# A change to a kernel

A Trainium2 kernel in Tile. Each change is traced through the code before it is run; then its result is given, and at the end why.

## The inputs

From the reference program:

~~~python
D_MODEL = 1024
BATCH = 1
SEQ = 512
DEPTH = 2
CTX_LEN = 256
GRID_W = 64
N_DIR = 2
MIX_W = 512
N_BRANCH = 3
HG_HEADS = 4
HG_DK = 128
HG_DV = MIX_W // HG_HEADS
ML_HEADS = 4
ML_DV = MIX_W // ML_HEADS
ML_DQK = ML_DV // 2
LRU_W = MIX_W
LRU_BLOCKS = 8
LRU_BD = LRU_W // LRU_BLOCKS
LRU_C = 8.0
CONV_W = 4
CONV_LEFT = 2
FFN_HIDDEN = ((8 * D_MODEL // 3 + 255) // 256) * 256
CHUNK = 64
EPS = 1e-6
NEG_BIG = -1e30
LB_TINY = 1e-30
IN_SIZES = (
    HG_HEADS * HG_DK,
    HG_HEADS * HG_DV,
    HG_HEADS * HG_DV,
    N_DIR * HG_HEADS * HG_DK,
    ML_HEADS * ML_DQK,
    ML_HEADS * ML_DQK,
    ML_HEADS * ML_DV,
    ML_HEADS * ML_DV,
    N_DIR * ML_HEADS,
    N_DIR * ML_HEADS,
    LRU_W,
    LRU_W,
    N_BRANCH * D_MODEL,
)
N_IN = sum(IN_SIZES)
ML_FGATE_IDX = 9
N_MIX_PARTS = 12
kernel_name = 'hybrid_hgrn2_mlstm_rglru_dit_trunk'
~~~

The reference program's inputs, by name, type and shape:

~~~text
x: float32 [1, 512, 1024]
c: float32 [1, 1024]
ctx: float32 [1, 256, 1024]
c_ctx: float32 [1024]
w_ada: float32 [2, 1024, 6144]
b_ada: float32 [2, 6144]
ln1: float32 [2, 1024]
w_in: float32 [2, 1024, 8208]
b_in: float32 [2, 8208]
hg_lb_raw: float32 [2, 2, 512]
hg_norm: float32 [2, 512]
ml_norm: float32 [2, 512]
conv_w: float32 [2, 4, 512]
conv_b: float32 [2, 512]
lru_gate_w: float32 [2, 2, 2, 8, 64, 64]
lru_gate_b: float32 [2, 2, 2, 512]
lru_lambda: float32 [2, 2, 512]
w_branch: float32 [2, 3, 512, 1024]
w_out: float32 [2, 1024, 1024]
ln2: float32 [2, 1024]
w_ffn_in: float32 [2, 1024, 5632]
w_ffn_out: float32 [2, 2816, 1024]
final_norm: float32 [1024]
~~~

## The kernel

This version passes the check below. Parts that the changes do not touch are left out, as marked.

~~~python
from contextlib import ExitStack
from itertools import chain
import concourse.bass as bass
import concourse.tile as tile
from concourse import mybir
from concourse._compat import with_exitstack
F32 = mybir.dt.float32
F32R = mybir.dt.float32r
I32 = mybir.dt.int32
U8 = mybir.dt.uint8
AF = mybir.ActivationFunctionType
OP = mybir.AluOpType
AX = mybir.AxisListType
D = 1024
NK = 8
CTX = 256
LAT = 512
T = CTX + LAT
NCH = 6
GW = 64
GR = 8
FFN = 2816
HID_PARTS = ((0, 8), (8, 8), (16, 6))
EPS = 1e-6
LRU_C = 8.0
GELU_C = 0.7978845608028654
O_Q, O_V, O_G, O_F = 0, 512, 1024, 1536
O_MQ, O_MK, O_MV, O_MO = 2560, 2816, 3072, 3584
O_IG, O_LX, O_LY, O_GATE = 4096, 4112, 4624, 5136
ORD = ((0, 1, 2, 3, 4, 5), (1, 0, 5, 4, 3, 2))
LEVELS = (1, 2, 4, 8, 16, 32, 64)
BUFS = {
    "q": 2, "F": 4, "K": 4, "Q": 4, "ks": 3, "kt": 2, "sd": 2, "o": 2, "th": 2, "z": 1, "v": 6,
    "bh": 8, "hid": 17, "gt": 3, "ny": 4, "tok": 6, "aw": 12, "jk": 1, "zs": 4, "adar": 2, "xn": 8,
}
M_ORDER = (("v", T), ("z", T), ("o", T), ("kt", T), ("ks", 384), ("F", T), ("sd", T), ("th", T), ("q", T), ("K", T), ("Q", T))
HOIST = 4000
@with_exitstack
def trunk_kernel(ctx: ExitStack, tc: tile.TileContext, a: dict, out: bass.AP):
    nc = tc.nc
    PSUM = bass.MemoryType.PSUM
    const = ctx.enter_context(tc.tile_pool(name="const", bufs=1))
    hp = ctx.enter_context(tc.tile_pool(name="hp", bufs=16))
    wp = ctx.enter_context(tc.tile_pool(name="wp", bufs=2))
    sm = ctx.enter_context(tc.tile_pool(name="sm", bufs=4))
    pp = ctx.enter_context(tc.tile_pool(name="pp", bufs=4, space=PSUM))
    dr = ctx.enter_context(tc.tile_pool(name="dr", bufs=1, space=bass.MemoryType.DRAM))
    n_names = [0]
    hoist = [0]
    part = [""]
    def nm(p):
        n_names[0] += 1
        return f"{part[0]}{p}{n_names[0]}"
    pool = [None]
    def S(tag, n=T, dt=F32, p=128):
        return pool[0].tile([p, n], dt, tag=tag, name=nm(tag), bufs=BUFS[tag])
    def phase(name, order=()):
        st = ExitStack()
        pool[0] = st.enter_context(tc.tile_pool(name=name, bufs=1, reuse_waits="tile"))
        for tag, n in order:
            S(tag, n)
        return st
    def H():
        return hp.tile([128, T], F32R, tag="h", name=nm("h"))
    def small(n, tag, p=128, dt=F32, bufs=4):
        return sm.tile([p, n], dt, tag=tag, name=nm(tag), bufs=bufs)
    def acc(dt=F32):
        return pp.tile([128, 512], dt, tag="acc", name=nm("acc"))
    def mx(dt=F32):
        return pp.tile([128, 512], dt, tag="mx", name=nm("mx"), bufs=2)
    def pl(dt=F32):
        return pp.tile([128, 512], dt, tag="pl", name=nm("pl"), bufs=2)
    def dram(shape):
        n = nm("d")
        return dr.tile(shape, F32, tag=n, name=n)
    def raw(ap, off, dims):
        return bass.AP(tensor=ap.tensor, offset=ap.offset + off, ap=[ap.ap[0]] + [list(d) for d in dims])
    V, ACT, G, PE = nc.vector, nc.scalar, nc.gpsimd, nc.tensor
    def ld(o, i):
        nc.sync.dma_start(o, i)
    ii = const.tile([128, 128], I32, name="ii")
    jj = const.tile([128, 128], I32, name="jj")
    G.iota(ii, pattern=[[0, 128]], base=0, channel_multiplier=1)
    G.iota(jj, pattern=[[1, 128]], base=0, channel_multiplier=0)
    ident = const.tile([128, 128], F32, name="ident")
    V.tensor_tensor(ident, ii, jj, op=OP.is_equal)
    ones = const.tile([128, 1], F32, name="ones")
    V.memset(ones, 1.0)
    crow = const.tile([16, 128], F32, name="crow")
    ld(crow[0:8], a["c"].rearrange("b (k p) -> (b k) p", p=128))
    ld(crow[8:16], a["c_ctx"].rearrange("(k p) -> k p", p=128))
    stp = phase("stp")
    tokst, awt = [], {}
    def tok_load(j0, j1):
        for j in range(j0, j1):
            t = S("tok", D)
            ld(t, a["ctx"][0, j * 128:(j + 1) * 128] if j < 2 else a["x"][0, (j - 2) * 128:(j - 1) * 128])
            tokst.append(t)
    def ada_src(l, s, j):
        return a["w_ada"][l][s * 256:(s + 1) * 256, j * 512:(j + 1) * 512].rearrange("(k p) c -> p k c", p=128)
    def aw_load(j):
        awt[j] = []
        for s in range(4):
            w = S("aw", 1024).rearrange("p (k c) -> p k c", k=2)
            ld(w, ada_src(0, s, j))
            awt[j].append(w)
    def rows(ap):
        return ap.rearrange("(r p) -> r p", p=128)
# ... lines 109 to 111 left out
    for l in range(2):
# ... lines 113 to 121 left out
        if l == 0:
            specs[0] += [("lb", a["hg_lb_raw"].rearrange("l d (t p) -> (l d t) p", p=128), 16)]
        for i, sp_ in enumerate(specs):
            n = sum(s[2] for s in sp_)
            vt_ = const.tile([128, n], F32, name=f"vec{l}{i}")
            vtiles.append((sp_, vt_, n))
            r = 0
            for name, src, k in sp_:
                vec[l][name] = vt_[:, r:r + k]
                r += k
    def vec_dma(i):
        sp_, vt_, n = vtiles[i]
        st = small(128, "vst", bufs=2)
        r = 0
        for name, src, k in sp_:
            ld(st[r:r + k], src)
            r += k
        return st
    def vec_load(i, st=None):
        _, vt_, n = vtiles[i]
        st = st or vec_dma(i)
        ps = pl()
        PE.transpose(ps[:, :n], st[:n], ident[:n, :n])
        V.tensor_copy(vt_, ps[:, :n])
    ps = pl()
    PE.transpose(ps[:, :16], crow, ident[:16, :16])
    csb = const.tile([128, 16], F32, name="csb")
    V.tensor_copy(csb, ps[:, :16])
    csg = const.tile([128, 16], F32, name="csg")
    ACT.activation(csg, csb, AF.Sigmoid)
    V.tensor_tensor(csg, csg, csb, op=OP.mult)
    csk = const.tile([128, 8, 2], F32, name="csk")
    V.tensor_copy(csk, csg.rearrange("p (s k) -> p k s", s=2))
    vst0 = vec_dma(0)
    aw_load(0)
    aw_load(2)
    tok_load(0, 2)
    aw_load(1)
    tok_load(2, 6)
    mod = [const.tile([128, 48, 2], F32, name=f"mod{l}") for l in range(2)]
    def split_w(w, n, wh, wl):
        ACT.activation(wh[:, :n], w[:, :n], AF.Copy)
        V.tensor_tensor(wl[:, :n], w[:, :n], wh[:, :n].bitcast(F32), op=OP.subtract)
    WN = 1088
    def wtiles():
        w = wp.tile([128, WN], F32, tag="w", name=nm("w"), bufs=2)
        wh = wp.tile([128, WN], F32R, tag="wh", name=nm("wh"), bufs=3)
        wl = wp.tile([128, WN], F32R, tag="wl", name=nm("wl"), bufs=3)
        return w, wh, wl
    def wload(src, r0, nk, c0, ncol, extra=None):
        with tc.high_priority(hoist[0]):
            w, wh, wl = wtiles()
            cw = ncol + (extra[1] if extra else 0)
            n = nk * cw
            v = w[:, :n].rearrange("p (k c) -> p k c", k=nk)
            ld(v[:, :, :ncol], src[r0:r0 + nk * 128, c0:c0 + ncol].rearrange("(k p) c -> p k c", p=128))
            if extra:
                ld(v[:, :, ncol:], src[r0:r0 + nk * 128, extra[0]:extra[0] + extra[1]].rearrange("(k p) c -> p k c", p=128))
            split_w(w, n, wh, wl)
        return (wh[:, :n].rearrange("p (k c) -> p k c", k=nk), wl[:, :n].rearrange("p (k c) -> p k c", k=nk))
    def ada_bias(l, j, p2):
        b = vec[l]["b_ada"][:, 4 * j:4 * j + 4]
        V.tensor_tensor(mod[l][:, 4 * j:4 * j + 4, :], p2, b[:, :, None].to_broadcast([128, 4, 2]), op=OP.add)
    def ada_pe(j):
        ps = pl()
        for s in range(4):
            w = awt[j][s]
            for k in range(2):
                kk = 2 * s + k
                PE.matmul(ps[0:2, :], csk[:, kk, :], w[:, k, :], start=kk == 0, stop=kk == 7)
        with tc.high_priority(HOIST):
            rw = S("adar", 512, p=2)
            V.tensor_copy(rw, ps[0:2, :])
            p2 = pl()
            for i in range(4):
                PE.transpose(p2[:, 2 * i:2 * i + 2], rw[:, i * 128:(i + 1) * 128], ident[0:2, 0:2])
            ada_bias(0, j, p2[:, 0:8].rearrange("p (i s) -> p i s", s=2))
    def ada_acc(ac, kk, wv):
        for i in range(2):
            if kk == 0:
                V.tensor_scalar(ac[i], wv, csk[:, kk, i:i + 1], None, op0=OP.mult)
            else:
                V.scalar_tensor_tensor(ac[i], wv, csk[:, kk, i:i + 1], ac[i], op0=OP.mult, op1=OP.add)
    def ada_reduce(l, j, ac):
        p2 = pl()
        for i in range(4):
            for k in range(2):
                PE.matmul(p2[:, 2 * i + k:2 * i + k + 1], ac[k][:, i * 128:(i + 1) * 128], ones, start=True, stop=True)
        ada_bias(l, j, p2[:, 0:8].rearrange("p (i s) -> p i s", s=2))
    def ada_steps(l, js):
        for j in js:
            ac = None
            for s in range(4):
                was, part[0] = part[0], f"ada{l}_{j}_"
                w = wp.tile([128, WN], F32, tag="w", name=nm("w"), bufs=2)
                wv = w[:, :1024].rearrange("p (k c) -> p k c", k=2)
                with tc.high_priority(HOIST):
                    ld(wv, ada_src(l, s, j))
                if s == 0:
                    ac = [S("ny", 512), S("ny", 512)]
                for k in range(2):
                    ada_acc(ac, 2 * s + k, wv[:, k, :])
                if s == 3:
                    ada_reduce(l, j, ac)
                part[0] = was
                yield
    nsc = [[const.tile([128, 8, 2], F32, name=f"nsc{l}{i}") for i in range(2)] for l in range(2)]
    def norm_scale(l, i, m0, m1):
        part = (1, 4)[i]
        lnv = vec[l][("ln1", "ln2")[i]]
        V.scalar_tensor_tensor(nsc[l][i][:, m0:m1], mod[l][:, part * 8 + m0:part * 8 + m1, :], 1.0,
                               lnv[:, m0:m1, None].to_broadcast([128, m1 - m0, 2]), op0=OP.add, op1=OP.mult)
    def rsqrt(o, x, shape, scale, eps, tag):
# ... lines 235 to 237 left out
        def small(_, tg, dt=F32):
            t = sm.tile([128, n], dt, tag=tg, name=nm(tg))
            return t.rearrange("p (h c) -> p h c", h=shape[0]) if len(shape) > 1 else t
        h = small(n, tag + "h")
        V.tensor_scalar(h, x, scale, eps, op0=OP.mult, op1=OP.add)
        ti = small(n, tag + "i", dt=I32)
        V.tensor_scalar(ti, h.bitcast(I32), 1, None, op0=OP.logical_shift_right)
# ... lines 245 to 258 left out
        V.tensor_scalar(t, e, 2.0, None, op0=OP.add)
        V.reciprocal(t, t)
        V.tensor_tensor(e, e, t, op=OP.mult)
        y2 = small(n, tag + "v", bufs=1)
        V.tensor_tensor(y2, e, e, op=OP.mult)
# ... lines 264 to 267 left out
        V.scalar_tensor_tensor(p, p, 1.0, e, op0=OP.add, op1=OP.mult)
        V.tensor_scalar(o, p, 2.0, None, op0=OP.mult)
    class Stat:
        def __init__(self, n):
            self.n, self.sq = n, None
        def add(self, x):
            t = S("ny", 512)[:, :self.n]
            ACT.activation(t, x, AF.Square)
            if self.sq is None:
                self.sq = t
            else:
                V.tensor_tensor(self.sq, self.sq, t, op=OP.add)
        def bcast(self):
            nch = self.n // 128
            ps = mx()
            for c in range(nch):
                PE.matmul(ps[:, c:c + 1], self.sq[:, c * 128:(c + 1) * 128], ones, start=True, stop=True)
            rs = small(nch, "nrs")
            rsqrt(rs, ps[:, :nch], (nch,), 1.0 / D, EPS, "nr")
            pb = mx()
            for c in range(nch):
                PE.transpose(pb[:, c * 128:(c + 1) * 128], rs[:, c:c + 1].to_broadcast([128, 128]), ident)
            return pb
    def norm_mod(l, i, xs, st, segs, hv):
        n = st.n
        pb = st.bcast()
        shift = (0, 3)[i]
        for m in range(NK):
            y = S("ny", 512)[:, :n]
            V.tensor_tensor(y, xs[m], pb[:, :n], op=OP.mult)
            for o0, o1, s, view in segs:
# ... lines 299 to 306 left out
                V.tensor_tensor(lo, yv, hi.bitcast(F32), op=OP.subtract)
    def dense(w, ah, al, groups, nk=NK, ao=0):
        wh, wl = w
        for off, n in groups:
            ps = acc()
            i = 0
            for k in range(nk):
                for A, B in ((wh, ah), (wh, al), (wl, ah)):
                    PE.matmul(ps[:, :n], A[:, k, :], B[k][:, off - ao:off - ao + n], start=(i == 0), stop=(i == 3 * nk - 1))
                    i += 1
            yield ps[:, :n], off, n
    ALL = ((0, 512), (512, 256))
    HG3 = ((0, 384), (384, 384))
    LATG = ((256, 512),)
    xsp = [dram([128, T]) for m in range(NK)]
    sp8, nsp8 = [], []
    lb = const.tile([128, 2, 8], F32, name="lb")
    oml = const.tile([128, 2, 8], F32, name="oml")
    lbm = const.tile([128, 2, 8], F32, name="lbm")
    def late_consts():
        for i in range(1, len(vtiles)):
            vec_load(i)
        for l in range(2):
            nb = const.tile([128, 32], F32, name=f"negb{l}")
            V.tensor_scalar(nb, vec[l]["b_lo"], -1.0, None, op0=OP.mult)
            negb[l] = nb
            hb = const.tile([128, 64], F32, name=f"halfb{l}")
            V.tensor_scalar(hb[:, :32], vec[l]["b_lo"], 0.5, None, op0=OP.mult)
            V.tensor_scalar(hb[:, 32:], vec[l]["b_hi"], 0.5, None, op0=OP.mult)
            halfb[l] = hb
# ... lines 337 to 352 left out
    def sp_consts():
        for l in range(2):
# ... lines 355 to 359 left out
            s8 = const.tile([128, 8], F32, name=f"sp8{l}")
            V.tensor_tensor(s8, nl, l1, op=OP.add)
            V.tensor_scalar(s8, s8, LRU_C, None, op0=OP.mult)
            n8 = const.tile([128, 8], F32, name=f"nsp8{l}")
            V.tensor_scalar(n8, s8, -1.0, None, op0=OP.mult)
            sp8.append(s8)
            nsp8.append(n8)
    hh = [H() for _ in range(NK)]
    hl = [H() for _ in range(NK)]
    part[0] = "st_"
    trs = small(6, "trs", bufs=1)
    tss = small(6, "tss", bufs=1)
    GRP = ((0, 2, 1), (2, 6, 0))
    tp = {}
    def st_norm(g):
        g0, g1, _ = GRP[g]
        for c in range(g0, g1):
            junk = S("jk", D)
            ACT.activation(junk, tokst[c], AF.Square, accum_out=tss[:, c:c + 1])
        with tc.high_priority(HOIST):
            rsqrt(trs[:, g0:g1], tss[:, g0:g1], (g1 - g0,), 1.0 / D, EPS, "tr")
            for c in range(g0, g1):
                V.tensor_scalar(tokst[c], tokst[c], trs[:, c:c + 1], None, op0=OP.mult)
    def st_transpose(g, m0):
        c0, c1, _ = GRP[g]
        for m in range(m0, m0 + 4):
            if g == 0 and m % 2 == 0:
                pc = mx()
            tp[m, g] = acc() if g else pc[:, (m % 2) * 256:(m % 2 + 1) * 256]
            for c in range(c0, c1):
                PE.transpose(tp[m, g][:, (c - c0) * 128:(c - c0 + 1) * 128], tokst[c][:, m * 128:(m + 1) * 128], ident)
    def st_mod(g, m0):
        c0, c1, s_ = GRP[g]
        n = (c1 - c0) * 128
        for m in range(m0, m0 + 4):
            sl = slice(c0 * 128, c1 * 128)
            sc, sh = nsc[0][0][:, m, s_:s_ + 1], mod[0][:, m, s_:s_ + 1]
            ps = tp[m, g]
            z = S("zs", 512)[:, :n]
            ACT.activation(hh[m][:, sl], ps[:, :n], AF.Identity, scale=sc, bias=sh)
            if g == 0:
                ACT.activation(z, ps[:, :n], AF.Identity, scale=sc, bias=sh)
            else:
                V.tensor_scalar(z, ps[:, :n], sc, sh, op0=OP.mult, op1=OP.add)
            V.tensor_tensor(hl[m][:, sl], z, hh[m][:, sl].bitcast(F32), op=OP.subtract)
    vec_load(0, vst0)
    lb_consts()
    ada_pe(0)
    v0w = [wload(a["w_in"][0], kh * 512, 4, O_V, 256) for kh in range(2)]
    aw_load(3)
    st_norm(0)
    ada_pe(2)
    norm_scale(0, 0, 0, 4)
    st_transpose(0, 0)
    st_mod(0, 0)
    ada_pe(1)
    st_norm(1)
    st_transpose(1, 0)
    st_mod(1, 0)
    ada_pe(3)
    with tc.high_priority(HOIST):
        norm_scale(0, 0, 4, 8)
    for g in range(2):
        st_transpose(g, 4)
        with tc.high_priority(HOIST if g == 0 else 0):
            st_mod(g, 4)
    stp.close()
    mlmask = const.tile([128, 2, 128], F32, name="mlmask")
    V.tensor_tensor(mlmask[:, 0], ii, jj, op=OP.is_le)
    V.tensor_tensor(mlmask[:, 1], ii, jj, op=OP.is_ge)
    V.tensor_scalar(mlmask, mlmask, 1.0, 1e30, op0=OP.subtract, op1=OP.mult)
    xr = const.tile([128, 128], I32, name="xr")
    V.tensor_tensor(xr, ii, jj, op=OP.bitwise_xor)
    lmask = {}
    for c in LEVELS:
        lt = small(128, "lt", bufs=2)
        V.tensor_scalar(lt, xr, float(2 * c), None, op0=OP.is_lt)
        lmask[c] = const.tile([128, 128], U8, name=f"lm{c}")
        V.scalar_tensor_tensor(lmask[c], xr, float(c), lt, op0=OP.is_ge, op1=OP.mult)
    rst = const.tile([64, T], F32, name="rst")
    G.memset(rst, 1.0)
    G.memset(rst[0:32].rearrange("p (c t) -> p c t", t=128)[:, :, 0:1], 0.0)
    G.memset(rst[32:64].rearrange("p (c t) -> p c t", t=128)[:, :, 127:128], 0.0)
    Pm = [[const.tile([128, 3, 128], F32, name=f"P{i}{g}") for g in range(2)] for i in range(2)]
    for i in range(2):
        for g in range(2):
            G.memset(Pm[i][g], 0.0)
    def bcol(l, c0):
        if c0 < 4096:
            return vec[l]["b_lo"][:, c0 // 128:c0 // 128 + 1]
        i = (c0 - 4112) // 128
        return vec[l]["b_hi"][:, i:i + 1]
    def nbcol(l, c0):
        return negb[l][:, c0 // 128:c0 // 128 + 1]
    def hbcol(l, c0):
        i = c0 // 128 if c0 < 4096 else 32 + (c0 - 4112) // 128
        return halfb[l][:, i:i + 1]
    qs = (nc.sync, nc.scalar)
    def layer(l, hh, hl):
        out_ch = range(NCH) if l == 0 else range(2, NCH)
        t0 = 0 if l == 0 else 256
        OG = ALL if l == 0 else LATG
        OT = slice(t0, T)
        no = T - t0
        c0_, nco = out_ch[0], len(out_ch)
        w_in = a["w_in"][l]
        def proj(c0, groups):
            w = wload(w_in, 0, NK, c0, 128)
            yield from dense(w, hh, hl, groups)
        def proj_tok(c0, ncol, extra, cb, ws=None):
            if ws is None:
                ws = [wload(w_in, kh * 512, 4, c0, ncol, extra) for kh in range(2)]
            n = ncol + (extra[1] if extra else 0)
            for c in range(NCH):
                ps = acc()
                i = 0
                for k in range(NK):
                    wh, wl = ws[k // 4]
                    for A, B in ((hh, wh), (hl, wh), (hh, wl)):
                        PE.matmul(ps[:, :n], A[k][:, c * 128:(c + 1) * 128], B[:, k % 4, :], start=(i == 0),
                                  stop=(i == 23))
                        i += 1
                cb(c, ps)
        vb = small(512, "vb", bufs=1)
        ld(vb, bass.AP(tensor=a["b_in"].tensor, offset=a["b_in"][l, O_V:O_V + 512].offset, ap=[[0, 128], [1, 512]]))
        vbm = small(528, "vbm", bufs=1)
        ld(vbm[:, :512], bass.AP(tensor=a["b_in"].tensor, offset=a["b_in"][l, O_MV:O_MV + 512].offset, ap=[[0, 128], [1, 512]]))
        ld(vbm[:, 512:], bass.AP(tensor=a["b_in"].tensor, offset=a["b_in"][l, O_IG:O_IG + 16].offset, ap=[[0, 128], [1, 16]]))
        mpool = phase(f"M{l}", M_ORDER)
        vt = [[S("v").rearrange("p (c v) -> p c v", c=3) for g in range(2)] for hf in range(2)]
        def v_half(hf):
            part[0] = f"L{l}v{hf}_"
            def cb(c, ps):
                V.tensor_tensor(vt[hf][c // 3][:, c % 3, :], ps[:, :256], vb[:, hf * 256:(hf + 1) * 256], op=OP.add)
            proj_tok(O_V + hf * 256, 256, None, cb, v0w if l == 0 and hf == 0 else None)
        def vhg(c, h):
            return vt[h // 2][c // 3][:, c % 3, (h % 2) * 128:(h % 2 + 1) * 128]
        za = [dram([128, T]) for _ in range(4)]
        zb = [dram([128, T]) for _ in range(4)]
        zc = [dram([128, T]) for _ in range(4)]
        def head_norm_out(os_, nw, gts, zs, tagp, zt="z"):
            k = len(os_)
            red = small(k * 6, tagp + "red", bufs=2).rearrange("p (h c) -> p h c", h=k)
            for i, o in enumerate(os_):
                sq = S(zt)
                ov = o.rearrange("p (c v) -> p c v", c=NCH)[:, c0_:]
                sv = sq.rearrange("p (c v) -> p c v", c=NCH)[:, c0_:]
                ACT.activation(sv, ov, AF.Square)
                V.tensor_reduce(red[:, i, c0_:], sv, axis=AX.X, op=OP.add)
            rs = small(k * 6, tagp + "rs", bufs=2).rearrange("p (h c) -> p h c", h=k)
            rsqrt(rs[:, :, c0_:], red[:, :, c0_:], (k, nco), 1.0 / 128, EPS, tagp)
            for i, o in enumerate(os_):
                ov = o.rearrange("p (c v) -> p c v", c=NCH)[:, c0_:]
                V.tensor_tensor(ov, ov, rs[:, i, c0_:, None].to_broadcast([128, nco, 128]), op=OP.mult)
                z = S(zt)
                for off, n in OG:
                    ps = mx()
                    for c in range(off // 128, (off + n) // 128):
                        PE.transpose(ps[:, c * 128 - off:(c + 1) * 128 - off], o[:, c * 128:(c + 1) * 128], ident)
                    V.scalar_tensor_tensor(z[:, off:off + n], ps[:, :n], nw(i), gts[i][:, off:off + n], op0=OP.mult, op1=OP.mult)
                ld(zs[i][:, OT], z[:, OT])
        def hgrn(h):
            part[0] = f"L{l}hg{h}_"
            P = Pm[h % 2]
            q = S("q")
            gt = S("th")
            def silu_proj(dst, col):
                for ps, off, n in proj(col, OG):
                    sl = dst[:, off:off + n]
                    ACT.activation(sl, ps, AF.Sigmoid, bias=bcol(l, col))
                    V.scalar_tensor_tensor(sl, ps, bcol(l, col), sl, op0=OP.add, op1=OP.mult)
            silu_proj(q, O_Q + h * 128)
            F = [S("F").rearrange("p (d t) -> p d t", d=2) for g in range(2)]
            K = [S("K").rearrange("p (d t) -> p d t", d=2) for g in range(2)]
            for d in range(2):
                col = O_F + d * 512 + h * 128
                om, lm = oml[:, l, d * 4 + h:d * 4 + h + 1], lbm[:, l, d * 4 + h:d * 4 + h + 1]
                for ps, off, n in proj(col, HG3):
# ... lines 538 to 541 left out
                    V.tensor_scalar(K[g][:, d], K[g][:, d], om, None, op0=OP.mult)
            silu_proj(gt, O_G + h * 128)
            rng = []
            for g in range(2):
                lc = [c - 3 * g for c in out_ch if c // 3 == g]
                rng.append((lc[0], lc[-1] + 1))
            Q = []
            dps = pl()
            for g in range(2):
                a0, a1 = rng[g]
                s_, e_ = a0 * 128, a1 * 128
                ks = S("ks", 384)
                V.tensor_tensor(ks[:, s_:e_], K[g][:, 0, s_:e_], K[g][:, 1, s_:e_], op=OP.add)
                V.tensor_tensor(ks[:, s_:e_], ks[:, s_:e_], q[:, g * 384 + s_:g * 384 + e_], op=OP.mult)
                for c in range(a0, a1):
                    PE.matmul(dps[:, 3 * g + c:3 * g + c + 1], ks[:, c * 128:(c + 1) * 128], ones, start=True, stop=True)
                Qg = S("Q").rearrange("p (d t) -> p d t", d=2)
                V.tensor_tensor(Qg[:, :, s_:e_], F[g][:, :, s_:e_],
# ... lines 560 to 564 left out
            def comp(X, c, a0, a1):
                n = (a1 - a0) * 128
                dims = [[2 * c, n // (2 * c)], [384 + c, 2]] + ([[1, c]] if c > 1 else [])
                return raw(X[:, 0, 0:1], a0 * 128, dims)
            for c in LEVELS:
                for g in range(2):
                    a0, a1 = rng[g]
                    n = (a1 - a0) * 128
                    ks = S("ks", 384)
                    dims = [[2 * c, n // (2 * c)], [c, 2]] + ([[1, c]] if c > 1 else [])
                    ACT.activation(raw(ks[:, 0:1], a0 * 128, dims), comp(K[g], c, a0, a1), AF.Copy)
                    pv = pl()
                    for j in range(a0, a1):
                        PE.matmul(pv[:, j * 128:(j + 1) * 128], ks[:, j * 128:(j + 1) * 128], comp(Q[g], c, j, j + 1),
                                  start=True, stop=True)
                    V.copy_predicated(P[g][:, a0:a1], lmask[c][:, None, :].to_broadcast([128, a1 - a0, 128]),
# ... lines 581 to 591 left out
            for d in range(2):
                kt = S("kt").rearrange("p (c k) -> p c k", c=NCH)
                need = sorted(ORD[d][:-1])
                for g in range(2):
# ... lines 596 to 606 left out
                    for r0, r1 in runs:
                        ACT.activation(kt[:, r0:r1], ps[:, (r0 - 3 * g) * 128:(r1 - 3 * g) * 128].rearrange("p (c k) -> p c k", k=128), AF.Copy)
                sd = S("sd").rearrange("p (c k) -> p c k", c=NCH)
                us = {}
                for i0 in (0, 4):
                    ups = mx()
                    for i in range(i0, min(i0 + 4, 5)):
                        c = ORD[d][i]
                        us[i] = ups[:, (i - i0) * 128:(i - i0 + 1) * 128]
                        PE.matmul(us[i], kt[:, c], vhg(c, h), start=True, stop=True)
                for i in range(5):
                    c = ORD[d][i]
                    if i == 0:
                        V.tensor_copy(sd[:, 0], us[0])
                    else:
                        tcol = F[c // 3][:, 1 - d, c % 3:c % 3 + 1]
                        V.scalar_tensor_tensor(sd[:, i], sd[:, i - 1], tcol, us[i], op0=OP.mult, op1=OP.add)
                st.append(sd)
            o = S("o")
            for g in range(2):
                a0, a1 = rng[g]
                ps = mx()
                for j in range(a0, a1):
# ... lines 630 to 632 left out
                    PE.matmul(po, P[g][:, j], vhg(c, h), start=True, stop=not prev)
                    for i, (d, ix) in enumerate(prev):
                        PE.matmul(po, Q[g][:, 1 - d, j * 128:(j + 1) * 128], st[d][:, ix], start=False, stop=i == len(prev) - 1)
                for j in range(a0, a1):
                    c = 3 * g + j
                    V.scalar_tensor_tensor(o[:, c * 128:(c + 1) * 128], vhg(c, h), dcol[:, c:c + 1],
                                           ps[:, j * 128:(j + 1) * 128], op0=OP.mult, op1=OP.add)
            head_norm_out([o], lambda i: vec[l]["hgn"][:, h:h + 1], [gt], [za[h]], "hn")
        for hf in range(2):
            v_half(hf)
            if l == 0 and hf == 0:
                late_consts()
            hgrn(2 * hf)
            hoist[0] = HOIST
            hgrn(2 * hf + 1)
            if l == 0 and hf == 0:
                sp_consts()
        gw = a["lru_gate_w"][l]
        def lru(i):
# ... lines 652 to 658 left out
            for s0, s1 in ((0, CTX), (CTX, T)):
                for j, dlt in ((0, -2), (1, -1), (3, 1)):
                    o0, o1 = s0 + max(0, -dlt), s1 - max(0, dlt)
                    V.scalar_tensor_tensor(xc[:, o0:o1], x[:, o0 + dlt:o1 + dlt], cw(j), xc[:, o0:o1], op0=OP.mult, op1=OP.add)
            wg = S("th", 512).rearrange("p (z c) -> p z c", z=4)
            G.memset(wg, 0.0)
            for b in range(2):
# ... lines 666 to 668 left out
            for d in range(2):
# ... lines 670 to 678 left out
                ACT.activation(s_r, s_r, AF.Tanh, scale=sp8[l][:, d * 4 + i:d * 4 + i + 1])
                a2 = S("kt")
                V.tensor_tensor(a2, av, av, op=OP.mult)
                V.scalar_tensor_tensor(s_r, a2, 1.0, s_r, op0=OP.add, op1=OP.mult)
# ... lines 683 to 698 left out
            V.tensor_tensor(t2[:, OT], t2[:, OT], y[:, OT], op=OP.mult)
            ACT.activation(th[:, OT], t2[:, OT], AF.Tanh, scale=GELU_C)
            V.scalar_tensor_tensor(y[:, OT], th[:, OT], 1.0, y[:, OT], op0=OP.add, op1=OP.mult)
            V.tensor_tensor(hs[0][:, OT], hs[0][:, OT], hs[1][:, OT], op=OP.add)
            V.scalar_tensor_tensor(y[:, OT], y[:, OT], 0.5, hs[0][:, OT], op0=OP.mult, op1=OP.mult)
# ... lines 704 to 707 left out
        mv = [S("v", 516).rearrange("p (h v) -> p h v", v=129)[:, :4] for c in range(NCH)]
        Gi = S("ks", NCH * 64).rearrange("p (c r) -> p c r", c=NCH)
        Gf = S("ks", NCH * 64).rearrange("p (c r) -> p c r", c=NCH)
        G.memset(Gi, 0.0)
        G.memset(Gf, 0.0)
        fpre = small(48, "fpre", bufs=1)
        for hf in range(2):
            def cb(c, ps, hf=hf):
                V.tensor_tensor(mv[c][:, 2 * hf:2 * hf + 2, 0:128], ps[:, :256].rearrange("p (h v) -> p h v", h=2),
                                vbm[:, hf * 256:(hf + 1) * 256].rearrange("p (h v) -> p h v", h=2), op=OP.add)
                if hf == 1:
                    V.tensor_tensor(Gi[:, c].rearrange("p (d x) -> p d x", d=2)[:, :, 0:4],
                                    ps[:, 256:264].rearrange("p (d x) -> p d x", d=2),
                                    vbm[:, 512:520].rearrange("p (d x) -> p d x", d=2), op=OP.add)
                    V.tensor_tensor(fpre[:, c * 8:c * 8 + 8], ps[:, 264:272], vbm[:, 520:528], op=OP.add)
            proj_tok(O_MV + hf * 256, 256, (O_IG, 16) if hf else None, cb)
        for c in range(NCH):
            G.memset(mv[c][:, :, 128:129], 1.0)
        l1 = small(48, "lsl", bufs=1)
        log1p_exp_neg_abs(l1, fpre, 48, "ls")
        V.tensor_scalar(fpre, fpre, 0.0, None, op0=OP.min)
# ... lines 729 to 750 left out
        V.tensor_tensor(Ri, Ri, b_, op=OP.subtract)
        V.tensor_tensor(b_, b_, m_, op=OP.subtract)
# ... lines 753 to 777 left out
        def mlstm(p):
# ... lines 779 to 782 left out
            for ps, off, n in proj(O_MK + p * 128, ALL):
                ACT.activation(kp[:, off:off + n], ps, AF.Identity, bias=bcol(l, O_MK + p * 128))
            ths = [S("th"), S("th")]
            for i in range(2):
                col = O_MO + (2 * p + i) * 128
                for ps, off, n in proj(col, OG):
                    ACT.activation(ths[i][:, off:off + n], ps, AF.Tanh, scale=0.5, bias=hbcol(l, col))
                V.tensor_scalar(ths[i][:, OT], ths[i][:, OT], 0.5, 0.5, op0=OP.mult, op1=OP.add)
            kt = S("kt")
            for g in range(2):
                ps = mx()
                for c in range(3):
                    PE.transpose(ps[:, c * 128:(c + 1) * 128], kp[:, (3 * g + c) * 128:(3 * g + c + 1) * 128], ident)
                ACT.activation(kt[:, g * 384:(g + 1) * 384], ps[:, :384], AF.Copy)
            wb, cst = [], []
            kws = []
            for d in range(2):
                kw = S("K")
                V.tensor_tensor(kw.rearrange("p (c h k) -> p c h k", c=NCH, h=2), kt.rearrange("p (c h k) -> p c h k", c=NCH, h=2),
                                cW[:, :, 32 * d + 2 * p:32 * d + 2 * p + 2, None].to_broadcast([128, NCH, 2, 64]), op=OP.mult)
                kws.append(kw)
            for d in range(2):
# ... lines 805 to 810 left out
                kw = kws[d]
                cs = S("F" if p == 0 else "sd", 645).rearrange("p (c v) -> p c v", v=129)[:, :5]
                us = {}
                for i0 in (0, 3):
# ... lines 815 to 843 left out
                    ps = pl()
                    PE.matmul(ps[:, 0:128], kp[64 * b:64 * b + 64, c * 128:(c + 1) * 128],
                              qp[64 * b:64 * b + 64, c * 128:(c + 1) * 128], start=True, stop=True)
                    pu, uu = [t[:, :512].rearrange("p (d h t) -> p d h t", d=2, h=2)[:, :, b, :] for t in (pt, ub)]
                    V.tensor_tensor(pu, ps[:, None, 0:128].to_broadcast([128, 2, 128]), uu, op=OP.mult)
                for b in range(2):
                    po = mx()
                    for d in range(2):
                        ix = ORD[d].index(c) - 1
                        pv = po[:, d * 129:(d + 1) * 129]
                        k = 2 * d + b
                        PE.matmul(pv, pt[:, k * 128:(k + 1) * 128], mv[c][:, 2 * p + b, :], start=True, stop=ix < 0)
                        if ix >= 0:
                            PE.matmul(pv, wb[d][64 * b:64 * b + 64, c * 128:(c + 1) * 128],
                                      cst[d][64 * b:64 * b + 64, ix, :], start=False, stop=True)
                    rd = small(2, "mrd", bufs=4)
                    ACT.activation(rd, po[:, 0:258].rearrange("p (d v) -> p d v", v=129)[:, :, 128], AF.Abs)
                    V.tensor_tensor(rd, rd, cE[:, c].rearrange("p (d x) -> p d x", d=2)[:, :, 2 * p + b], op=OP.max)
                    V.reciprocal(rd, rd)
                    o = hsl[b][:, c * 128:(c + 1) * 128]
                    ACT.activation(o, po[:, 0:128], AF.Identity, scale=rd[:, 0:1])
                    V.scalar_tensor_tensor(o, po[:, 129:257], rd[:, 1:2], o, op0=OP.mult, op1=OP.add)
            head_norm_out(hsl, lambda i: vec[l]["mln"][:, 2 * p + i:2 * p + i + 1], ths, zb[2 * p:2 * p + 2], "mn", "K")
        for p in range(2):
            mlstm(p)
        mpool.close()
        bpool = phase(f"B{l}")
        XO = t0
        def B(tag, dt=F32):
            return S(tag, no, dt)
        def gate(br, m, gt):
            col = O_GATE + br * D + m * 128
            for ps, off, n in proj(col, OG):
                ACT.activation(gt[:, off - XO:off - XO + n], ps, AF.Tanh, scale=0.5, bias=hbcol(l, col))
            return gt
        filler = iter(())
        if l == 0:
            filler = ada_steps(0, range(4, 10))
        part[0] = f"L{l}br0_"
        mg = [gate(0, m, B("hid")) for m in range(NK)]
        mh, mlo = [], []
        for n_, (br, zs) in enumerate(((0, za), (2, zc), (1, zb))):
            part[0] = f"L{l}br{br}_"
            bh, bl = [], []
            for i in range(4):
                z = B("gt")
                ld(z, zs[i][:, OT])
                zh, zl = B("bh", F32R), B("bh", F32R)
                ACT.activation(zh, z, AF.Copy)
                V.tensor_tensor(zl, z, zh.bitcast(F32), op=OP.subtract)
                bh.append(zh)
                bl.append(zl)
            gts = [gate(br, m, B("gt")) for m in range(2)] if n_ else []
            for m in range(NK):
                w = wload(a["w_branch"][l, br], 0, 4, m * 128, 128)
                gt = gts.pop(0) if n_ else mg[m]
                for ps, off, n in dense(w, bh, bl, OG, nk=4, ao=XO):
                    sl = slice(off - XO, off - XO + n)
                    V.scalar_tensor_tensor(gt[:, sl], gt[:, sl], 1.0, ps, op0=OP.add, op1=OP.mult)
                    if n_:
                        V.tensor_tensor(mg[m][:, sl], mg[m][:, sl], gt[:, sl], op=OP.add)
                if n_ == 2:
                    h_, l_ = B("hid", F32R), B("hid", F32R)
                    ACT.activation(h_, mg[m], AF.Copy, scale=0.5)
                    V.scalar_tensor_tensor(l_, mg[m], 0.5, h_.bitcast(F32), op0=OP.mult, op1=OP.subtract)
                    mh.append(h_)
                    mlo.append(l_)
                    mg[m] = None
                next(filler, None)
                if n_ and m + 2 < NK:
                    gts.append(gate(br, m + 2, B("gt")))
        for _ in filler:
            pass
        part[0] = f"L{l}out_"
        GA = (0, 512) if l == 0 else (256, 256)
        GB = (512, 256)
        xs = []
        for m in range(NK):
            x = B("bh")
            if l == 0:
                tk = B("gt").rearrange("p (c t) -> p c t", t=128)
                ld(tk[:, 0:2], a["ctx"][0, :, m * 128:(m + 1) * 128].rearrange("(c p) d -> p c d", p=128))
                ld(tk[:, 2:6], a["x"][0, :, m * 128:(m + 1) * 128].rearrange("(c p) d -> p c d", p=128))
# ... lines 927 to 933 left out
            xs.append(x)
        xn = xs if l == 0 else [S("xn", 512) for _ in range(NK)]
        h2h = [H() for _ in range(NK)]
        h2l = [H() for _ in range(NK)]
        def segs(off, n):
            return [(o, e, 1 if o < CTX else 0) for o, e in ((off, min(off + n, CTX)), (max(off, CTX), off + n)) if o < e]
        def resid(m, part, ps, off, n):
            for o, e, s_ in segs(off, n):
                xv = xn[m][:, o - XO:e - XO]
                V.scalar_tensor_tensor(xv, ps[:, o - off:e - off], mod[l][:, part * 8 + m, s_:s_ + 1], xv, op0=OP.mult, op1=OP.add)
        if l == 0:
            norm_scale(0, 1, 0, 8)
        for off, n in (GA, GB):
            st = Stat(n)
            for m in range(NK):
                w = wload(a["w_out"][l], 0, NK, m * 128, 128)
                for ps, _, _ in dense(w, mh, mlo, ((off, n),), ao=XO):
                    if l == 0:
                        resid(m, 2, ps, off, n)
                    else:
                        c_ = (off - 256) // GR
                        xv = xs[m].rearrange("p (r c) -> p c r", c=GW)[:, c_:c_ + n // GR, :]
                        V.scalar_tensor_tensor(xn[m][:, off - 256:off - 256 + n].rearrange("p (c r) -> p c r", r=GR),
                                               ps.rearrange("p (c r) -> p c r", r=GR), mod[l][:, 16 + m, 0:1], xv, op0=OP.mult, op1=OP.add)
                st.add(xn[m][:, off - XO:off - XO + n])
            norm_mod(l, 1, [x[:, off - XO:off - XO + n] for x in xn], st, [(o - off, e - off, s_, None) for o, e, s_ in segs(off, n)],
                     lambda m, o, e: (h2h[m][:, off + o:off + e], h2l[m][:, off + o:off + e]))
        w_fi, w_fo = a["w_ffn_in"][l], a["w_ffn_out"][l]
        if l == 0:
            filler = chain(ada_steps(0, (10, 11)), ada_steps(1, range(12)))
        hid = {}
        def ffn_in(j, up, w, groups):
            if not up:
                hid[j] = [B("gt"), None, None]
            elif hid[j][1] is None:
                hid[j][1:] = B("hid", F32R), B("hid", F32R)
            gt, zh, zl = hid[j]
            for ps, off, n in dense(w, h2h, h2l, groups):
                sl = slice(off - XO, off - XO + n)
                if not up:
                    ACT.activation(gt[:, sl], ps, AF.Sigmoid)
                    V.tensor_tensor(gt[:, sl], gt[:, sl], ps, op=OP.mult)
                else:
                    V.tensor_tensor(gt[:, sl], gt[:, sl], ps, op=OP.mult)
                    ACT.activation(zh[:, sl], gt[:, sl], AF.Copy)
                    V.tensor_tensor(zl[:, sl], gt[:, sl], zh[:, sl].bitcast(F32), op=OP.subtract)
        def wffn(j, up):
            return wload(w_fi, 0, NK, up * FFN + j * 128, 128)
        for pi, (j0, nj) in enumerate(HID_PARTS):
            part[0] = f"L{l}ffn{pi}_"
            units = [(j, up) for j in range(j0, j0 + nj) for up in range(2)]
            if pi == 0:
                ws = [wffn(*u) for u in units[:3]]
                for g in (GA, GB):
                    for u, w in zip(units[:3], ws):
                        if g is GB and not u[1]:
                            gt = hid[u[0]][0]
                            for ps, off, n in dense(w, h2h, h2l, (g,)):
                                sl = slice(off - XO, off - XO + n)
                                ACT.activation(gt[:, sl], ps, AF.Sigmoid)
                                V.tensor_tensor(gt[:, sl], gt[:, sl], ps, op=OP.mult)
                        else:
                            ffn_in(*u, w, (g,))
                units = units[3:]
            for j, up in units:
                for _ in range(1 + up):
                    next(filler, None)
                ffn_in(j, up, wffn(j, up), OG)
            dh = [hid[j][1] for j in range(j0, j0 + nj)]
            dl = [hid[j][2] for j in range(j0, j0 + nj)]
            if pi < 2:
                for m in range(NK):
                    w = wload(w_fo, j0 * 128, nj, m * 128, 128)
                    for ps, off, n in dense(w, dh, dl, OG, nk=nj, ao=XO):
# ... lines 1008 to 1010 left out
        if l == 0:
            norm_scale(1, 0, 0, 8)
            norm_scale(1, 1, 0, 8)
            nh, nl = [H() for _ in range(NK)], [H() for _ in range(NK)]
        else:
            nh = nl = None
            fnb = [B("bh") for _ in range(2)]
            for hf in range(2):
                ld(fnb[hf], bass.AP(tensor=a["final_norm"].tensor, offset=a["final_norm"][hf * 512:hf * 512 + 1].offset, ap=[[0, 128], [1, 512]]))
        for off, n in (GA, GB):
            if l == 0:
                st = Stat(n)
            else:
                tkp = [[t() for _ in range(2)] for t in (mx, pl)]
            for m in range(NK):
                w = wload(w_fo, j0 * 128, nj, m * 128, 128)
                for ps, _, _ in dense(w, dh, dl, ((off, n),), nk=nj, ao=XO):
                    resid(m, 5, ps, off, n)
                xv = xn[m][:, off - XO:off - XO + n]
                if l == 0:
                    st.add(xv)
# ... lines 1032 to 1034 left out
            if l == 0:
                def hv(m, o, e):
                    if off + o < CTX:
                        return nh[m][:, off + o:off + e], nl[m][:, off + o:off + e]
                    r0, r1 = (off + o - CTX) // GW, (off + e - CTX) // GW
                    return [t[m][:, CTX:T].rearrange("p (c r) -> p r c", r=GR)[:, r0:r1, :] for t in (nh, nl)]
                norm_mod(1, 0, [x[:, off:off + n] for x in xn], st,
                         [(o - off, e - off, s_, (lambda y: y.rearrange("p (r c) -> p r c", c=GW)) if o >= CTX else None)
                          for o, e, s_ in segs(off, n)], hv)
                if off + n == T:
                    for m in range(NK):
                        ld(xsp[m][:, CTX:T], xn[m][:, CTX:T])
            else:
                for c in range(2):
                    ss = small(2, "fss")
                    for hf in range(2):
                        junk = S("ny", 512)
                        ACT.activation(junk, tkp[c][hf], AF.Square, accum_out=ss[:, hf:hf + 1])
                    s1 = small(1, "fs1")
                    V.tensor_tensor(s1, ss[:, 0:1], ss[:, 1:2], op=OP.add)
                    rs = small(1, "frs")
                    rsqrt(rs, s1, (1,), 1.0 / D, EPS, "fr")
                    cb_ = (off - 256) // GR + 16 * c
                    for hf in range(2):
                        o = B("bh")
                        V.scalar_tensor_tensor(o, tkp[c][hf], rs[:, 0:1], fnb[hf], op0=OP.mult, op1=OP.mult)
                        qs[hf].dma_start(out[0].rearrange("(r c) d -> c r d", c=GW)[cb_:cb_ + 16, :, hf * 512:(hf + 1) * 512], o)
        bpool.close()
        return nh, nl
    nh = layer(0, hh, hl)
    layer(1, nh[0], nh[1])
_INS = ['x', 'c', 'ctx', 'c_ctx', 'w_ada', 'b_ada', 'ln1', 'w_in', 'b_in', 'hg_lb_raw', 'hg_norm', 'ml_norm',
        'conv_w', 'conv_b', 'lru_gate_w', 'lru_gate_b', 'lru_lambda', 'w_branch', 'w_out', 'ln2',
        'w_ffn_in', 'w_ffn_out', 'final_norm']
_OUTS = [((1, 512, 1024), 'float32')]
def kernel(**inputs):
# ... lines 1071 to 1077 left out
    for name in _INS:
        v = _np.ascontiguousarray(inputs[name])
        arrays[f"in_{name}_dram"] = v
        args[name] = nc.dram_tensor(f"in_{name}_dram", v.shape, _mybir.dt.from_np(v.dtype), kind="ExternalInput").ap()
    outs = []
    for i, (shape, dtype) in enumerate(_OUTS):
        dt = _mybir.dt.from_np(_np.dtype(dtype))
        outs.append(nc.dram_tensor(f"out_{i}_dram", shape, dt, kind="ExternalOutput").ap())
# ... lines 1086 to 1090 left out
~~~

## The check

Each version is built for the chip and then run in the instruction-level simulator with its race detector on. The run must end, and the outputs must be finite and agree with the reference within bounds. A version can fail by a data race, a semaphore race, a deadlock, NaN or inf, wrong values, a read of memory that it has not written, or a refusal by the build. The simulator fills memory that was never written with NaN and refuses most reads of bytes that still belong to an earlier tile. Tile gives a tile its slot at its first write; tiles of one tag take their slots in the order in which the code first writes them, while other ready work may be reordered; a deadlock over slots is found when the kernel is built.

## Change 1, to the kernel above

~~~diff
--- before.py
+++ after.py
@@ -30,10 +30,10 @@
 ORD = ((0, 1, 2, 3, 4, 5), (1, 0, 5, 4, 3, 2))
 LEVELS = (1, 2, 4, 8, 16, 32, 64)
 BUFS = {
-    "q": 2, "F": 4, "K": 4, "Q": 4, "ks": 3, "kt": 2, "sd": 2, "o": 2, "th": 2, "z": 1, "v": 6,
-    "bh": 8, "hid": 17, "gt": 3, "ny": 4, "tok": 6, "aw": 12, "jk": 1, "zs": 4, "adar": 2, "xn": 8,
+    "q": 2, "F": 4, "K": 4, "Q": 3, "ks": 3, "kt": 2, "sd": 2, "o": 2, "th": 2, "z": 1, "v": 6,
+    "bh": 8, "hid": 14, "gt": 2, "ny": 4, "tok": 6, "aw": 10, "jk": 1, "zs": 4, "adar": 2, "xn": 8,
 }
-M_ORDER = (("v", T), ("z", T), ("o", T), ("kt", T), ("ks", 384), ("F", T), ("sd", T), ("th", T), ("q", T), ("K", T), ("Q", T))
+M_ORDER = (("v", 516), ("z", T), ("o", T), ("kt", T), ("ks", 384), ("F", T), ("sd", T), ("th", T), ("q", T), ("K", T), ("Q", T))
 HOIST = 4000
 @with_exitstack
 def trunk_kernel(ctx: ExitStack, tc: tile.TileContext, a: dict, out: bass.AP):
@@ -158,6 +158,7 @@
     tok_load(0, 2)
     aw_load(1)
     tok_load(2, 6)
+    extra = [const.tile([128, T], F32, name=f"extra{i}") for i in range(3)]
     mod = [const.tile([128, 48, 2], F32, name=f"mod{l}") for l in range(2)]
     def split_w(w, n, wh, wl):
         ACT.activation(wh[:, :n], w[:, :n], AF.Copy)
@@ -486,14 +487,14 @@
         ld(vbm[:, :512], bass.AP(tensor=a["b_in"].tensor, offset=a["b_in"][l, O_MV:O_MV + 512].offset, ap=[[0, 128], [1, 512]]))
         ld(vbm[:, 512:], bass.AP(tensor=a["b_in"].tensor, offset=a["b_in"][l, O_IG:O_IG + 16].offset, ap=[[0, 128], [1, 16]]))
         mpool = phase(f"M{l}", M_ORDER)
-        vt = [[S("v").rearrange("p (c v) -> p c v", c=3) for g in range(2)] for hf in range(2)]
+        vt = [[S("v", 516)[:, :512].rearrange("p (c v) -> p c v", c=2) for g in range(3)] for hf in range(2)]
         def v_half(hf):
             part[0] = f"L{l}v{hf}_"
             def cb(c, ps):
-                V.tensor_tensor(vt[hf][c // 3][:, c % 3, :], ps[:, :256], vb[:, hf * 256:(hf + 1) * 256], op=OP.add)
+                V.tensor_tensor(vt[hf][c // 2][:, c % 2, :], ps[:, :256], vb[:, hf * 256:(hf + 1) * 256], op=OP.add)
             proj_tok(O_V + hf * 256, 256, None, cb, v0w if l == 0 and hf == 0 else None)
         def vhg(c, h):
-            return vt[h // 2][c // 3][:, c % 3, (h % 2) * 128:(h % 2 + 1) * 128]
+            return vt[h // 2][c // 2][:, c % 2, (h % 2) * 128:(h % 2 + 1) * 128]
         za = [dram([128, T]) for _ in range(4)]
         zb = [dram([128, T]) for _ in range(4)]
         zc = [dram([128, T]) for _ in range(4)]
@@ -880,7 +881,7 @@
         if l == 0:
             filler = ada_steps(0, range(4, 10))
         part[0] = f"L{l}br0_"
-        mg = [gate(0, m, B("hid")) for m in range(NK)]
+        mg = [gate(0, m, extra[m][:, :no] if m < 3 else B("hid")) for m in range(NK)]
         mh, mlo = [], []
         for n_, (br, zs) in enumerate(((0, za), (2, zc), (1, zb))):
             part[0] = f"L{l}br{br}_"
~~~

### Trace

1. The diff, hunk by hunk.
 - `BUFS`: "Q" 4→3, "hid" 17→14, "gt" 3→2, "aw" 12→10. In `M_ORDER`, "v" goes from T (768) to 516 columns.
 - `extra`: three new [128, 768] F32 tiles in the const pool.
 - `vt`: per half, three "v" tiles of 516 columns (512 used, two chunks of 256) replace two of 768 columns (three chunks). The index in `v_half` and `vhg` becomes `c // 2`, `c % 2`.
 - `mg`: m = 0, 1, 2 go to `extra[m][:, :no]`, the other five stay in "hid".

2. Index check of `vt`. Chunk c = 0 gives tile 0 slot 0, c = 3 gives tile 1 slot 1, c = 5 gives tile 2 slot 1. Each slot is 256 columns, and 2 × 256 = 512 ≤ 516. `vhg(5, 3)` reads `vt[1][2][:, 1, 128:256]`, which `cb(5, ps)` of half 1 wrote. Writer and readers use the same formula, so every chunk is written before `hgrn` reads it through a tracked tile.

3. Count of "v". The list makes 2 × 3 = 6 tiles against `"v": 6`. `mv` then makes six more as `S("v", 516)`, first written in the `proj_tok(O_MV ...)` callbacks, after all four `hgrn` calls in code order. The last use of `vt` is the `V.scalar_tensor_tensor(o[...], vhg(c, h), ...)` of head 3, which needs nothing from `mv`. Does half 1 need a slot held by half 0? No, six slots hold both halves. Parts of `lru` and `mlstm` are left out, so a further use of "v" there cannot be excluded; the printed lines show none.

4. "Q" with three slots. `hgrn` makes two per head (g = 0, 1). Head 1 takes the third slot and then waits for head 0's first Q tile, whose last read is head 0's output matmul. That matmul needs no later Q, so the wait ends. Parts of `mlstm` are left out, and its use of "Q" is not judged.

5. "aw" with ten slots. `aw_load(0)`, `aw_load(2)`, `aw_load(1)` ask for 12 tiles. The 11th DMA waits for a tile of `awt[0]`, released by the matmuls of `ada_pe(0)`. Those read `csk` and `awt[0]`. `crow` and `vst0` were loaded earlier on the sync queue, and `tok_load(0, 2)` also precedes the blocked load. `awt[3]` brings the total to 16: tiles 11 to 14 take `awt[0]`'s four slots, 15 and 16 take two of `awt[2]`'s after `ada_pe(2)`. Neither `ada_pe` reads anything queued behind the blocked DMAs, so this only costs time.

6. "gt" with two slots. In a branch with n_ ≥ 1, `gts` holds gates m and m+1; gate m+2 is made after gate m's last read in `mg[m] += gt`. Two live tiles suffice. In the first FFN part the three units (0,0), (0,1), (1,0) hold gt 0 and gt 1, and gt 2 comes after unit (0,1) has finished on GB. Two suffice there as well.

7. Names and operands. `extra` is also a parameter of `wload` and `proj_tok`, but `layer` itself has no such local, so `extra[m]` is the list. In layer 0 `no` is 768, in layer 1 it is 512; `gate` writes columns 0 to `no` before any read, through ScalarE from PSUM into SBUF, which is legal.

8. "hid" in the branch phase: do 14 slots hold what is live? The first writes are `mg[3..7]`, five tiles. With n_ == 2 each m runs `h_, l_ = B("hid", F32R), B("hid", F32R)`, and both stay in `mh` and `mlo`. The last read of `mg[m]` is the instruction that writes l_: `V.scalar_tensor_tensor(l_, mg[m], 0.5, h_.bitcast(F32), ...)`.
 - m = 0: 5 + 2 = 7 live. m = 1: 9. m = 2: 11; the freed `mg[0..2]` are in `extra` and give no "hid" slot back.
 - m = 3: 13 at the peak, 12 after `mg[3]` goes.
 - m = 4: 4 mg + 10 = 14 at the peak, 13 after `mg[4]` goes.
 - m = 5: `mg[5..7]` hold 3, earlier pairs hold 10, h_ takes slot 14. l_ needs a 15th.

9. Can any of those 14 be freed before l_ of m = 5 is written? `mg[5]` is released only after that same instruction. `mg[6]` and `mg[7]` are released after their own l_ writes, which come later in the tag's order. The ten older h_/l_ tiles are read by `dense(w, mh, mlo, ((off, n),), ao=XO)`, where each output group reads all k = 0..7, including `mlo[5]` itself, and the reads go on to m = 7 of GB. So l_ waits for a release that waits for l_. The cycle holds on every schedule.

10. Is there some other outlet? Moving three `mg` tiles to `extra` would help if the peak were made of `mg`, but the final set is 8 `mh` + 8 `mlo` = 16 tiles, all needed together by w_out. 16 exceeds 14 even with no `mg` in "hid" at all. The old 17 equals 16 plus `mg[7]`, exactly the peak of the old loop.

11. The FFN repeats the fault. `HID_PARTS` has nj = 8, and `hid[j][1:] = B("hid", F32R), B("hid", F32R)` makes 16 tiles, all read by `dense(w, dh, dl, ...)`. Fourteen slots cannot hold them either.

12. Space. Const grows by 3 × 3072 = 9216 bytes per partition. Phase B gives back 3 × 3072 ("hid") + 3072 ("gt"). Phase M gives back 6 × (3072 − 2064) + 3072 = 9120 before padding. The start phase gives back 2 × 4096 = 8192. Net growth is about 0.1 KiB in M and 1 KiB at the start; the total cannot be formed from the printed lines, so a refusal for space is possible but not shown.

13. Weighing. Indexing, "v", "aw", "gt" and the new operands close. The "hid" count does not: layer 0, branch loop, m = 5, the l_ write waits for ever for a slot. It is certain on every schedule, and such a cycle over slots is found when the kernel is built. The forecast is a deadlock; a refusal for space is the lesser alternative.

Verdict before the run: it deadlocks (chance of passing: 2 in 100).

### Result

The version deadlocked.

~~~text
DeadlockException: Deadlock detected!
Tile L0br1_hid1282_7845 (needed by I-7847, InstTensorScalarPtr from kernel.py::909) is waiting for a slot of tag 'hid' of pool 'B0' (bufs=14); all of that tag's slots are held by L0br0_hid979_5726, L0br0_hid985_5785, L0br0_hid991_5844, L0br1_hid1206_7305, L0br1_hid1207_7306, L0br1_hid1222_7412, L0br1_hid1223_7413, L0br1_hid1236_7517, L0br1_hid1237_7518, L0br1_hid1250_7622, L0br1_hid1251_7623, L0br1_hid1265_7737, L0br1_hid1266_7738, L0br1_hid1281_7844.
Tile L0out_wh1371_8252 (needed by I-8255, InstActivation from kernel.py::164) is waiting for a slot of tag 'wh' of pool 'wp' (bufs=3); all of that tag's slots are held by L0out_wh1356_8145, L0out_wh1361_8180, L0out_wh1366_8216.
Tile L0out_w1380_8323 (needed by I-8326, InstDMACopy from kernel.py::80) is waiting for a slot of tag 'w' of pool 'wp' (bufs=2); all of that tag's slots are held by L0out_w1370_8251, L0out_w1375_8287.
If the tiles on a line above must be live at the same time, raise bufs= for their tag or give some of them another tag.
  line 1087, in kernel: with _tile.TileContext(nc) as tc:
~~~

## Trying a fix

Steps 8 and 9 found this fault: line 909 is the l_ write of m = 5, L0br1_hid1282_7845 the fifteenth tile. The 14 holders are three mg tiles (979, 985, 991) and eleven of h_/l_. Step 11 names the FFN's like fault, mended too.

~~~diff
--- before.py
+++ after.py
@@ -159,5 +159,5 @@
     aw_load(1)
     tok_load(2, 6)
-    extra = [const.tile([128, T], F32, name=f"extra{i}") for i in range(3)]
+    extra = [const.tile([128, T], F32R, name=f"extra{i}") for i in range(3)]
     mod = [const.tile([128, 48, 2], F32, name=f"mod{l}") for l in range(2)]
     def split_w(w, n, wh, wl):
@@ -873,4 +873,6 @@
         def B(tag, dt=F32):
             return S(tag, no, dt)
+        def pair(i):
+            return [extra[k][:, :no] if k < 3 else B("hid", F32R) for k in (2 * i, 2 * i + 1)]
         def gate(br, m, gt):
             col = O_GATE + br * D + m * 128
@@ -882,5 +884,5 @@
             filler = ada_steps(0, range(4, 10))
         part[0] = f"L{l}br0_"
-        mg = [gate(0, m, extra[m][:, :no] if m < 3 else B("hid")) for m in range(NK)]
+        mg = [gate(0, m, B("hid")) for m in range(NK)]
         mh, mlo = [], []
         for n_, (br, zs) in enumerate(((0, za), (2, zc), (1, zb))):
@@ -905,5 +907,5 @@
                         V.tensor_tensor(mg[m][:, sl], mg[m][:, sl], gt[:, sl], op=OP.add)
                 if n_ == 2:
-                    h_, l_ = B("hid", F32R), B("hid", F32R)
+                    h_, l_ = pair(m)
                     ACT.activation(h_, mg[m], AF.Copy, scale=0.5)
                     V.scalar_tensor_tensor(l_, mg[m], 0.5, h_.bitcast(F32), op0=OP.mult, op1=OP.subtract)
@@ -968,5 +970,5 @@
                 hid[j] = [B("gt"), None, None]
             elif hid[j][1] is None:
-                hid[j][1:] = B("hid", F32R), B("hid", F32R)
+                hid[j][1:] = pair(j % 8)
             gt, zh, zl = hid[j]
             for ps, off, n in dense(w, h2h, h2l, groups):
~~~

With three of the sixteen h_/l_ tiles in `extra`, the m-th l_ write finds 8 - m mg tiles and 2m - 1 hid pair tiles from m = 1 on: 14 at m = 7. An FFN part needs 13. No bytes are added, and F32R keeps its width. Reuse of `extra` by later FFN parts waits for earlier reads. The risks are the left-out lines and a later shortage of "gt", whose printed uses need two. A pass is likely. Chance of passing: 87 in 100.

The patched version passed the check.

The run confirms that 14 "hid" slots suffice once `extra` holds three pair tiles; it was not on a chip. The patch cures the fault. It gives up the placement of `mg[0..2]` in `extra`, but keeps the tiles and every reduced count. In the FFN a new write to an `extra` tile waits for that tile's earlier reads, much as a reused slot waits for its release. The FFN hunk was not tested alone, so the need for it rests on the count.

## Why change 1 failed

The deciding rule is that a tile keeps its slot until its last accessor. The message lists the holders, and the code shows that each is still to be read or is released only after the waiting write. In the kernel before the change, 17 slots covered a peak of 10 + m at the `l_` write of each m. Moving `mg` tiles that die early leaves that late peak too high for 14 slots, while pair tiles in `extra` take their places off it for good.

On a chip. The build stops while the instructions are being ordered, so no program exists and nothing reaches a chip.

The trace in hindsight. Steps 8 and 9 decided it, counted to the very tile the message names. They hold on a recount, as do the old peak of 17 and the byte sums 9216, 9120 and 8192. Step 12's sum for phase B holds for layer 0 only: in layer 1 `no` is 512, so a tile of "hid" or "gt" has 2048 bytes per partition, the four slots give back 8192, and the net growth there is 1 KiB, which the step left out.

Step 11's second fault, 16 FFN tiles against 14 slots, holds by count but was not reached. The patched version puts three of the 16 in `extra` and leaves 13 in "hid".

The doubts on "Q", "v", "aw" and "gt" are settled as far as the check goes, since the patched version keeps 3, 6, 10 and 2. Steps 3 and 4 had rested partly on left-out lines of `lru` and `mlstm`. The space doubt of step 12 is settled too: the patched version keeps all those sizes, adds no bytes and was not refused.

To carry over. When a tag's `bufs` is cut and some of its tiles are moved to other storage, recount the live tiles per loop trip: moving the tiles that die first does not lower the late peak, and the set read together at the end (here 8 `mh` plus 8 `mlo`) is a floor for all the storage that holds it.
